# A change to a kernel

A Trainium2 kernel in raw Bass. Each change is traced through the code before it is run; then its result is given, and at the end why.

## The inputs

From the reference program:

~~~python
D_MODEL = 1024
BATCH = 1
SEQ = 1024
DEPTH = 1
HEAD_DIM = 64
NSA_HEADS = 4
NSA_KV_HEADS = 1
NSA_GROUP = NSA_HEADS // NSA_KV_HEADS
CMP_BLOCK = 32
CMP_STRIDE = 16
SEL_BLOCK = 32
SEL_TOPK = 4
WINDOW = 512
FORCE_SCORE = 1.0e4
S5_WIDTH = 256
S5_GROUP = 16
S5_GROUPS = S5_WIDTH // S5_GROUP
S5_STATE = 64
SB_HEADS = 4
D_FF = 2048
CONV_WIDTH = 3
Q_BLOCK = 128
NORM_EPS = 1e-6
NEG_INF = -1e30
N_BRANCHES = 3
NSA_Q = NSA_HEADS * HEAD_DIM
NSA_KV = NSA_KV_HEADS * HEAD_DIM
SB_WIDTH = SB_HEADS * HEAD_DIM
OFF_NSA_Q = 0
OFF_CMP = OFF_NSA_Q + NSA_Q
OFF_SEL = OFF_CMP + 2 * NSA_KV
OFF_WIN = OFF_SEL + 2 * NSA_KV
OFF_NSA_G = OFF_WIN + 2 * NSA_KV
OFF_S5 = OFF_NSA_G + NSA_HEADS * 3
OFF_SB = OFF_S5 + S5_WIDTH
OFF_MG = OFF_SB + 3 * SB_WIDTH
IN_COLS = OFF_MG + N_BRANCHES * D_MODEL
kernel_name = 'hybrid_nsa_s5_stickbreak_convffn'
~~~

The reference program's inputs, by name, type and shape:

~~~text
x: float32 [1, 1024, 1024]
norm_mix: float32 [1, 1024]
w_in: float32 [1, 1024, 4748]
nsa_q_gain: float32 [1, 64]
nsa_k_gain: float32 [1, 3, 64]
cmp_pe: float32 [1, 32, 64]
cmp_wk: float32 [1, 1, 32, 64, 64]
cmp_wv: float32 [1, 1, 32, 64, 64]
s5_a_re: float32 [1, 16, 64]
s5_a_im: float32 [1, 16, 64]
s5_log_dt: float32 [1, 16]
s5_b_re: float32 [1, 16, 64, 16]
s5_b_im: float32 [1, 16, 64, 16]
s5_c_re: float32 [1, 16, 16, 64]
s5_c_im: float32 [1, 16, 16, 64]
s5_d: float32 [1, 16, 16]
s5_w_glu: float32 [1, 256, 256]
w_br_nsa: float32 [1, 256, 1024]
w_br_s5: float32 [1, 256, 1024]
w_br_sb: float32 [1, 256, 1024]
w_out: float32 [1, 1024, 1024]
norm_ffn: float32 [1, 1024]
w_up: float32 [1, 1024, 4096]
conv_w: float32 [1, 3, 4096]
conv_b: float32 [1, 4096]
w_down: float32 [1, 2048, 1024]
~~~

## The kernel

This version passes the check below. Parts that the changes do not touch are left out, as marked.

~~~python
from contextlib import ExitStack
import concourse.bass as bass
from concourse import mybir
F32 = mybir.dt.float32
F32R = mybir.dt.float32r
BF16 = mybir.dt.bfloat16
I32 = mybir.dt.int32
ALU = mybir.AluOpType
ACT = mybir.ActivationFunctionType
AX = mybir.AxisListType
P = 128
D = 1024
L = 1024
KC = D // P
TB = L // P
HALF = 512
HD = 64
NH = 4
N_CMP = (L - 32) // 16 + 1
N_SEL = L // 32
TOPK = 4
FF = 2048
S5_CHUNK = 8
EPS = 1e-6
NEG = -1e30
FORCE = 1e4
SLOPES = [2.0 ** (-8.0 * (h + 1) / NH) for h in range(NH)]
SCALE = HD ** -0.5
GELU = ACT.Gelu_apprx_tanh
TWO_PI = 6.283185307179586
PI_A = 6.28125
PI_B = 0.0019350051879882812
PI_C = 3.0199159819567e-07
MAGIC = 12582912.0
OFF_Q, OFF_CMP, OFF_SEL, OFF_G, OFF_S5 = 0, 256, 384, 640, 652
OFF_SB, OFF_MG = 908, 1676
# ... lines 37 to 48 stand in the diff
PANELS += [("merge", (0, j)) for j in range(8)]
P_OUT = len(PANELS)
PANELS += [("out", (g, i)) for g in range(2) for i in range(4)]
# ... lines 52 to 60 stand in the diff
    ctx = ExitStack()
    with ctx:
        def sb(name, shape, dt=F32, at=ctx):
            return at.enter_context(nc.sbuf_tensor(name, shape, dt))
        def sem(name):
            return ctx.enter_context(nc.semaphore(name))
        ps = ctx.enter_context(nc.psum_tensor("ps", [P, 8, HALF], F32))
        hTh = sb("hTh", [P, KC, L], F32R)
        hTl = sb("hTl", [P, KC, L], F32R)
        raw = sb("raw", [P, 2, SLOT])
        wh = sb("wh", [P, 2, SLOT], F32R)
        wl = sb("wl", [P, 2, SLOT], F32R)
        zero1 = sb("zero1", [P, 1])
        ident = sb("ident", [P, P])
        ident16 = sb("ident16", [P, P], BF16)
        upper = sb("upper", [P, P])
        minus1 = sb("minus1", [P, P])
        strict = sb("strict", [P, P])
        diag_mask = sb("diag_mask", [P, P], BF16)
        edge_mask = sb("edge_mask", [P, P], BF16)
        diag_maskT = sb("diag_maskT", [P, P], BF16)
        edge_maskT = sb("edge_maskT", [P, P], BF16)
        cmp_mask = sb("cmp_mask", [P, TB, N_CMP], BF16)
        cmp_ok = sb("cmp_ok", [P, N_CMP])
        sel_m = sb("sel_m", [P, TB, N_SEL], BF16)
        sel_a = sb("sel_a", [P, TB, N_SEL], BF16)
        gain1 = sb("gain1", [P, KC])
        gain2 = sb("gain2", [P, KC])
        qgain = sb("qgain", [P, HD])
        kgain = sb("kgain", [P, 3, HD])
        peT = sb("peT", [P, 32])
        convw = sb("convw", [P, 3, 32])
        convb = sb("convb", [P, 32])
        rowss = sb("rowss", [P, 3, TB])
        gates = sb("gates", [P, TB, 12])
        small = sb("small", [P, 512])
        mix = ExitStack()
# ... lines 98 to 126 left out
        e_pow = [work0[:, 1024 * r:1024 * (r + 1)].rearrange("p (i m c) -> p i m c", i=8, m=8) for r in range(2)]
        x_st = [work0[:, 1024 * r:1024 * (r + 1)].rearrange("p (i j) -> p i j", i=8) for r in range(2)]
        c_pow = [work0[:, 2048 + 1024 * r:3072 + 1024 * r].rearrange("p (i m c) -> p i m c", i=8, m=8) for r in range(2)]
        mflat = mixT[:, :, :].rearrange("p a n -> p (a n)")
        mt = [mflat[:, 1024 * r:1024 * (r + 1)] for r in range(2)]
        dt4 = [mflat[:, 512 * r:512 * (r + 1)] for r in range(4)]
        def a3(o, n):
            return arena3[:, o:o + n]
        cT = [a3(0, 256), a3(256, 256)]
        cpack = [a3(512, 256), a3(768, 256)]
        b_bar = [a3(1024, 128), a3(1152, 128)]
        c_own = [a3(1280, 128), a3(1408, 128)]
        p_rev = [a3(1536 + 64 * i, 64).rearrange("p (i m) -> p i m", i=8) for i in range(2)]
        p_nat = [a3(1664 + 64 * i, 64).rearrange("p (i m) -> p i m", i=8) for i in range(2)]
        g_lag = a3(1792, 256)
        tab = [a3(2048 + 1024 * r, 1024).rearrange("p (i j) -> p i j", i=8) for r in range(2)]
        btmp = [a3(2048 + 128 * i, 128) for i in range(4)]
        craw = [a3(2560, 128), a3(2688, 128)]
        braw = [a3(2816, 128), a3(2944, 128)]
        def sm(i, n=8):
            return small[:, 8 * i:8 * i + n]
        def er(k, ri):
            return small[:, 352 + 80 * ri + 8 * k:360 + 80 * ri + 8 * k]
        a_pow = [[sm(27 + 2 * k), sm(28 + 2 * k)] for k in range(3)]
        mag8 = sm(33)
        row_even = small[:, 204:208]
        row_mask = small[:, 280:282]
        qS = arena1[:, 0:2048].rearrange("p (a n) -> p a n", a=2)
        kS = arena1[:, 2048:4096].rearrange("p (a n) -> p a n", a=2)
        vS = arena1[:, 4096:6144].rearrange("p (a n) -> p a n", a=8)
        work = [a3(512 * i, 512) for i in range(8)]
        zl, sp, lacc, wt = work[0:2], work[2:4], work[4:6], work[6:8]
        UNITS = [(h, q) for h2 in (0, 2) for q in range(2) for h in (h2, h2 + 1)]
        STEPS = []
        for g, (h, q) in enumerate(UNITS):
            for kb in range(4 * q + 3, -1, -1):
# ... lines 163 to 170 stand in the diff
        sq_tmp = arena1[:, 4096:6144]
        cmp_in = arena1[:, 0:32 * N_CMP].rearrange("p (l n) -> p l n", l=32)
        cmp_w = arena1[:, 2016:4064].rearrange("p (l e) -> p l e", l=32)
        q_tok = arena2[:, :].rearrange("p (t c) -> p t c", t=TB)
        kv_tok = a3(0, 2048).rearrange("p (t c) -> p t c", t=TB)
        kvcT = a3(2048, 1024)
        kcmpT, vcmp = a3(3072, 64), a3(3136, 64)
        NB = NH * N_CMP
        pcmp = arena2[:, 0:4 * NB].rearrange("p (n h c) -> p n h c", n=4, h=NH)
        pcT = [arena2[:, 1024:1536], arena2[:, 1536:2048]]
        wn = [arena2[:, 512 * i:512 * i + 512] for i in range(4)]
        php = a3(3200, 264).rearrange("p (n c) -> p n c", n=4)
        imp = a3(3464, 128).rearrange("p (n c) -> p n c", n=4)
        top8, tomark = a3(3592, 32), a3(3624, 32).rearrange("p (n c) -> p n c", n=4)
        mbias = a3(3656, 128).rearrange("p (n c) -> p n c", n=4)
        stat = [a3(3784 + 128 * i, 128).rearrange("p (h c) -> p h c", h=NH) for i in range(2)]
        score = small[:, 164:308].rearrange("p (n c) -> p n c", n=4)
        repl = small[:, 308:452].rearrange("p (n c) -> p n c", n=4)
        pmax = small[:, 452:468].rearrange("p (g h b) -> p g h b", g=2, h=NH)
        cmax, csum, rden, coef = small[:, 468:484], small[:, 484:500], small[:, 500:504], small[:, 504:508]
        gateT = merged[0:12, 6, :]
        kcn, kcsq = a3(3656, HD)[0:N_CMP], a3(3720, HD)[0:N_CMP]
        oacc = mixT[:, :, :].rearrange("p c l -> p (c l)").rearrange("p (n x) -> p n x", n=TB)
        th_s5, th_nsa = merged[:, 7, :], kvcT
        sems = {}
        def S(name):
            if name not in sems:
                sems[name] = sem(name)
            return sems[name]
        def n_prod(kind, arg):
            if kind == "col":
                return 2
            if kind == "row":
                return 1 if arg[1] == 0 else 4
            if kind == "gates":
                return 2
            if kind == "merge":
                return 4
            return 8 if arg[1] == 3 else 1
        def n_elem(kind):
            return {"col": 1024, "row": 1024, "gates": 96, "merge": 1280, "out": 1024}[kind]
        prod_after, n = [], 0
        for kind, arg in PANELS:
# ... lines 214 to 218 left out
        for p, (kind, arg) in enumerate(PANELS):
            per_slot[p % 2] += 32 if kind == "merge" else 16
# ... lines 221 to 278 left out
        def _(eng):
# ... lines 280 to 298 left out
            for p, (kind, arg) in enumerate(PANELS):
                if p >= 2:
                    eng.wait_ge(S("w_split"), p - 1)
# ... lines 302 to 305 left out
                                  w_in[0, :, arg:arg + P].rearrange("(k p) n -> p k n", p=P)).then_inc(landing, 16)
                elif kind == "row":
                    c0, i = arg
                    eng.dma_start(dst[:, 0:1024].rearrange("p (k n) -> p k n", k=4),
                                  w_in[0, i * 512:(i + 1) * 512, c0:c0 + 256].rearrange("(k p) n -> p k n", p=P)
                                  ).then_inc(landing, 16)
                elif kind == "gates":
                    eng.dma_start(dst[:, 0:96].rearrange("p (k n) -> p k n", k=KC),
                                  w_in[0, :, arg:arg + 12].rearrange("(k p) n -> p k n", p=P)).then_inc(landing, 16)
                elif kind == "merge":
                    b, j = arg
                    c0 = OFF_MG + b * D + j * P
                    eng.dma_start(dst[:, 0:1024].rearrange("p (k n) -> p k n", k=KC),
                                  w_in[0, :, c0:c0 + P].rearrange("(k p) n -> p k n", p=P)).then_inc(landing, 16)
                    eng.dma_start(dst[:, 1024:1280].rearrange("p (k n) -> p k n", k=2),
                                  w_mix[b][0, :, j * P:(j + 1) * P].rearrange("(k p) n -> p k n", p=P)
                                  ).then_inc(landing, 16)
                else:
                    g, i = arg
                    eng.dma_start(dst[:, 0:1024].rearrange("p (k n) -> p k n", k=2),
                                  w_out[0, i * 256:(i + 1) * 256, g * HALF:(g + 1) * HALF]
                                  .rearrange("(k p) n -> p k n", p=P)).then_inc(landing, 16)
                if p == 1:
                    load_x(range(4, TB))
                if p == 3:
                    load_constants()
                if p == 6:
                    eng.wait_ge(S("lag_read"), 1)
                    for m in range(S5_CHUNK):
                        eng.dma_start(lag_dram[:, :, S5_CHUNK - 1 - m, :],
                                      g_lag[16 * m:16 * m + 16, :].rearrange("p (g x) -> p g x", g=16)
                                      ).then_inc(S("lag_out"), 16)
                if p == 7:
                    eng.wait_ge(S("lag_out"), 16 * S5_CHUNK)
                    eng.wait_ge(S("toep_zero"), 1)
                    for r in range(S5_CHUNK):
                        eng.dma_start(toep[16 * r:16 * r + 16, :, 16 * r:P],
                                      lag_dram[:, :, 0:S5_CHUNK - r, :].rearrange("c g k x -> c g (k x)")
                                      ).then_inc(S("toep_in"), 16)
                if p == 9:
                    eng.wait_ge(S("s5_y_ps"), 4)
                    load(wglu.rearrange("p (k n) -> p k n", k=2), s5_w_glu[0].rearrange("(k p) n -> p k n", p=P), "wglu_in")
                if p == P_NSAPROJ:
                    eng.wait_ge(S("pv_done"), NS)
                    eng.dma_start(cmp_w[0:HD], cmp_wk[0, 0].rearrange("l d e -> d l e")).then_inc(S("cmpw_in"), 16)
                    eng.dma_start(cmp_w[HD:P], cmp_wv[0, 0].rearrange("l d e -> d l e")).then_inc(S("cmpw_in"), 16)
                if p == P_OUT + 1:
                    eng.wait_ge(S("mT_lo"), KC)
                    for hf in range(2):
                        eng.dma_start(merged[:, 4 * hf:4 * hf + 4, :],
                                      x[0, hf * HALF:(hf + 1) * HALF, :].rearrange("(t p) d -> p t d", p=P)
                                      ).then_inc(S("x_again"), 16)
            def load_up(j, k):
                eng.dma_start(raw[:, k, 0:1024].rearrange("p (k n) -> p k n", k=KC),
                              w_up[0, :, bass.ds(j * P + k * FF, P)].rearrange("(k p) n -> p k n", p=P)
                              ).then_inc(S(f"up_in{k}"), 16)
            for k in range(2):
                eng.wait_ge(S("w_split"), NP - 1 + k)
                load_up(0, k)
            eng.wait_ge(S("x2_part"), 16)
            for hf in range(2):
                eng.dma_start(x2_dram[hf * HALF:(hf + 1) * HALF, :].rearrange("(t p) d -> p t d", p=P),
                              merged[:, 4 * hf:4 * hf + 4, :]).then_inc(S("x2_saved"), 16)
            with eng.Fori(1, 16) as j:
                for k in range(2):
                    eng.wait_ge(S("up_split"), 2 * j + (k - 1))
                    load_up(j, k)
            for d in range(16):
                g, i = d // 8, d % 8
                if d < 2:
                    eng.wait_ge(S("up_split"), 31 + d)
                else:
                    eng.wait_ge(S("dn_split"), d - 1)
                eng.dma_start(raw[:, d % 2, 0:1024].rearrange("p (k n) -> p k n", k=2),
                              w_down[0, i * 256:(i + 1) * 256, g * HALF:(g + 1) * HALF]
                              .rearrange("(k p) n -> p k n", p=P)).then_inc(S(f"dn_in{d % 2}"), 16)
                if d == 3:
                    eng.wait_ge(S("act_done"), 16)
                    eng.wait_ge(S("x2_saved"), 32)
# ... lines 385 to 395 left out
        def _(eng):
# ... lines 397 to 413 left out
                eng.wait_ge(s_in, v_in)
                eng.tensor_tensor(wh[:, p, 0:n], raw[:, p, 0:n], zero1[:, 0:1].broadcast_to((P, n)),
                                  ALU.add).then_inc(s_hi[0], 1)
                eng.wait_ge(*s_hi)
                eng.tensor_tensor(wl[:, p, 0:n], raw[:, p, 0:n], wh[:, p, 0:n].bitcast(F32),
                                  ALU.subtract).then_inc(s_lo, 1)
            def split_panel(p):
                if p >= 2:
                    eng.wait_ge(S("prod"), prod_after[p - 2] + (p == 2))
                split(p % 2, n_elem(PANELS[p][0]), S(f"w_in{p % 2}"), landed[p], (S("w_hi"), p + 1), S("w_split"))
            split_panel(0)
            split_panel(1)
            then(eng.memset(upper[:, :], -1.0))
            select(upper[:, :], [[-1, P]], ALU.is_ge, 0.0, 0, 1)
            then(eng.memset(strict[:, :], 1.0))
            select(strict[:, :], [[1, P]], ALU.is_gt, 0.0, 0, -1)
            then(eng.memset(minus1[:, :], -1.0))
            then(eng.memset(diag_mask[:, :], 0.0))
            select(diag_mask[:, :], [[-1, P]], ALU.is_ge, NEG, 0, 1)
            then(eng.memset(edge_mask[:, :], 0.0))
            select(edge_mask[:, :], [[1, P]], ALU.is_gt, NEG, 0, -1)
            then(eng.memset(diag_maskT[:, :], 0.0))
            select(diag_maskT[:, :], [[1, P]], ALU.is_ge, NEG, 0, -1)
            then(eng.memset(edge_maskT[:, :], 0.0))
            select(edge_maskT[:, :], [[-1, P]], ALU.is_gt, NEG, 0, 1)
            then(eng.memset(cmp_mask[:, :, :], 0.0))
            select(cmp_mask[:, :, :], [[P, TB], [-16, N_CMP]], ALU.is_ge, NEG, -31, 1)
            then(eng.memset(cmp_ok[:, :], 1.0))
            select(cmp_ok[:, :], [[-16, N_CMP]], ALU.is_ge, 0.0, -31, 1)
            then(eng.memset(sel_m[:, :, :], 1.0))
            select(sel_m[:, :, :], [[P, TB], [-32, N_SEL]], ALU.is_ge, 0.0, -32, 1)
            then(eng.memset(sel_m[:, :, 0:1], 0.0))
            then(eng.memset(sel_a[:, :, :], 0.0))
            select(sel_a[:, :, :], [[P, TB], [-32, N_SEL]], ALU.is_ge, FORCE, -32, 1)
            select(sel_a[:, :, :], [[P, TB], [-32, N_SEL]], ALU.is_ge, -1.0, 0, 1)
            eng.memset(sel_a[:, :, 0:1], FORCE).then_inc(S("consts"), 1)
# ... lines 450 to 459 stand in the diff
            select(kwinT[64:96, :], [[0, L]], ALU.not_equal, 1.0, -1, 1)
            then(eng.iota(kselT[64:65, :], pattern=[[1, L]], base=0, channel_multiplier=0,
                          allow_small_or_imprecise_dtypes=True))
            then(eng.iota(kwinT[64:65, :], pattern=[[1, L]], base=0, channel_multiplier=0,
                          allow_small_or_imprecise_dtypes=True))
            then(eng.memset(kselT[96:P, :], 1.0))
            select(kselT[96:P, :], [[1, L]], ALU.is_ge, 0.0, 0, -32)
            select(kselT[96:P, :], [[-1, L]], ALU.is_ge, 0.0, 31, 32)
            then(eng.memset(php, 0.0))
            for i in range(4):
                then(eng.memset(score[:, :, 32 + i:33 + i], -2.0 - i))
                then(eng.memset(tomark[:, :, 4 + i:5 + i], -2.0 - i))
            for i in range(2):
                then(eng.memset(stat[i], 0.0))
                for h in range(NH):
                    then(eng.memset(stat[i][:, h, 0:1], SLOPES[h]))
            eng.wait_ge(S("kT_ps"), 4)
            then(eng.memset(kv_tok[:, :, 128:129], 1.0))
            then(eng.memset(kv_tok[:, :, 191:192], 1.0))
            then(eng.iota(kcmpT[64:65, 0:N_CMP], pattern=[[16, N_CMP]], base=31, channel_multiplier=0,
                          allow_small_or_imprecise_dtypes=True))
            eng.wait_ge(S("cmp_done"), 2)
            then(eng.memset(qT[64:P, :, :, :], 0.0))
            for h in range(NH):
# ... lines 484 to 490 stand in the diff
                split(k, 1024, S(f"up_in{k}"), 16, (S("up_hi"), k + 1), S("up_split"))
            with eng.Fori(1, 16) as j:
                for k in range(2):
                    eng.wait_ge(S("up_done"), 2 * j + (k - 1))
                    split(k, 1024, S(f"up_in{k}"), 16 * j + 16, (S("up_hi"), 2 * j + (k + 1)), S("up_split"))
            for d in range(16):
                if d < 2:
                    eng.wait_ge(S("up_done"), 31 + d)
                else:
                    dn_consumed(eng, d - 2)
                split(d % 2, 1024, S(f"dn_in{d % 2}"), 16 * (d // 2 + 1), (S("dn_hi"), d + 1), S("dn_split"))
        @block.tensor
        def _(eng):
            mm = eng.matmul
            def mm3(out_, ah, al, bh, bl, first, last):
                mm(out_, ah, bh, start=first, stop=False, skip_group_check=True)
                mm(out_, ah, bl, start=False, stop=False, skip_group_check=True)
                return mm(out_, al, bh, start=False, stop=last, skip_group_check=True)
            def norm_transposes(tag, hf):
                eng.wait_ge(S("ident_ready"), 1)
                for c in range(KC):
                    g = hf * KC + c
                    if g >= 8:
                        eng.wait_ge(S(tag + "lo"), g - 3)
                    elif tag == "n2":
                        eng.wait_ge(S("x2_part"), TB + g + 1)
                    for k in range(4):
                        t = 4 * hf + k
                        eng.wait_ge(S(tag + "xn"), t + 1)
                        ins = eng.transpose(ps[:, n_bank(g), k * P:(k + 1) * P],
                                            xn[t % 6][:, c * P:(c + 1) * P], ident[:, :])
                    ins.then_inc(S(tag + "ps"), 1)
            def panel_ready(p):
                eng.wait_ge(S("w_split"), p + 1)
            def col_half(p, hf, bank, part=None):
                s = p % 2
# ... lines 527 to 552 left out
            def merge_piece(q, piece):
                p = merge_panel(q)
                s = p % 2
                b0 = 4 if q < 6 else 0
                if piece < 2:
                    panel_ready(p)
                    if q == 0:
                        eng.wait_ge(S("glu_sig"), 4)
                    else:
                        eng.wait_ge(S("th_done"), 2 * (q - 1) + piece + 1)
                    col_half(p, piece, b0 + piece)
                    return
                if q % 8 == 0:
                    eng.wait_ge(S("br_ready"), 2 * (q // 8 + 1))
                for hf in range(2):
                    if q == 0:
                        eng.wait_ge(S("glu_sig"), 4)
                    elif q == 16:
                        eng.wait_ge(S("br_read"), 32)
                        eng.wait_ge(S("on_read"), 2 * TB)
                    else:
                        eng.wait_ge(S("br_read"), 2 * (q - 1) + hf + 1)
                    for k in range(2):
                        w = slice(1024 + k * P, 1024 + (k + 1) * P)
                        t = slice(hf * HALF, (hf + 1) * HALF)
                        ins = mm3(ps[:, b0 + 2 + hf, :], wh[:, s, w], wl[:, s, w], br_h[:, k, t], br_l[:, k, t],
                                  k == 0, k == 1)
                    ins.then_inc(S("prod"), 1)
# ... lines 581 to 698 left out
                    eng.wait_ge(S("w_exp"), c - 2)
                mm(ps[:, c % 3, c0:HALF], kS[r, h // 2, kb * P:(kb + 1) * P],
                   qS[r, h // 2, q * HALF + c0:(q + 1) * HALF], start=True, stop=True).then_inc(S("z_ready"), 1)
            def sb_r(c):
                g, h, q, kb, c0, first, last = STEPS[c]
                eng.wait_ge(S("sp_ready"), c + 1)
                ins = mm(ps[:, c % 3, c0:HALF], upper[:, :], sp[c % 2][:, c0:HALF],
                         start=False, stop=True, skip_group_check=True)
                if not first:
                    eng.wait_ge(S("lacc_ready"), c - g)
                    k = (4 * q + 3 - kb) % 2
                    ins = mm(ps[:, c % 3, c0:HALF], minus1[:, :], lacc[k][:, c0:HALF],
                             start=False, stop=True, skip_group_check=True)
                ins.then_inc(S("r_ready"), 1)
            def sb_pv(c):
                g, h, q, kb, c0, first, last = STEPS[c]
                eng.wait_ge(S("w_ready"), c + 1)
                if first and g >= 2:
                    eng.wait_ge(S("o_read"), g - 1)
                mm(ps[64 * (h % 2):64 * (h % 2) + 64, 3, c0:HALF], vS[:, kb, h * HD:(h + 1) * HD],
                   wt[c % 2][:, c0:HALF], start=first, stop=last, skip_group_check=True).then_inc(S("pv_done"), 1)
            eng.wait_ge(S("consts"), 1)
            for c in range(0, NS + 4, 2):
                for i in (c, c + 1):
                    if i < NS:
                        sb_z(i)
                if 1 <= c <= NS:
                    sb_r(c - 1)
                for i in (c - 3, c - 2):
                    if 0 <= i < NS:
                        sb_pv(i)
                if c < NS:
                    sb_r(c)
                if c == S5_OUT:
                    s5_outputs()
                if c == S5_Y:
# ... lines 735 to 745 stand in the diff
                eng.wait_ge(S("w_exp"), NS)
                col_half(p, hf, hf)
            def q_bank(b):
                if b < 2:
                    eng.wait_ge(S("main_free"), 17 + b)
                else:
                    eng.wait_ge(S("o_read"), 8)
            row_panels(p + 1, q_bank)
            row_panels(p + 3, lambda b: eng.wait_ge(S("main_free"), 19 + b))
            panel_ready(p + 5)
            for hf in range(2):
                eng.wait_ge(S("main_free"), 23 + hf)
                for kc in range(KC):
                    w = slice(kc * 12, kc * 12 + 12)
                    t = slice(hf * HALF, (hf + 1) * HALF)
# ... lines 761 to 767 stand in the diff
            for tb in range(TB):
                ins = eng.transpose(ps[:, 0, tb * 12:tb * 12 + 12], gateT[:, tb * P:(tb + 1) * P], ident[0:12, 0:12])
            ins.then_inc(S("gate_ps"), 1)
            eng.wait_ge(S("k_normed"), 1)
            eng.wait_ge(S("br_read"), 12)
            for b in range(4):
                for k in range(4):
                    t, c0 = 4 * (b % 2) + k, 128 * (b // 2)
                    ins = eng.transpose(ps[0:HD, 4 + b, k * P:(k + 1) * P], kv_tok[:, t, c0:c0 + HD], ident[:, :])
                ins.then_inc(S("kT_ps"), 1)
            eng.wait_ge(S("cmpw_in"), 32)
            eng.wait_ge(S("cmp_in"), 1)
            for b in range(2):
                r = slice(64 * b, 64 * b + 64)
                if b == 0:
                    eng.wait_ge(S("gates_ready"), 1)
                else:
                    eng.wait_ge(S("main_free"), 24)
                for l in range(32):
                    ins = mm(ps[0:N_CMP, b, 0:HD], cmp_in[r, l, :], cmp_w[r, l, :], start=l == 0, stop=l == 31)
                ins.then_inc(S("cmp_done"), 1)
            eng.wait_ge(S("kcmp_normed"), 1)
            eng.wait_ge(S("main_free"), 25)
            eng.transpose(ps[0:HD, 2, 0:N_CMP], kcn, ident[0:N_CMP, 0:N_CMP]
                          ).then_inc(S("kcmpT_ps"), 1)
            def fill(k):
                q, r = 6 + k // 10, k % 10
                p = merge_panel(q)
                if r < 8:
                    hf = r // 4
                    if r == 0:
                        panel_ready(p)
                    if r % 4 == 0:
                        if q == 6:
                            eng.wait_ge(S("cmp_read"), 1 + hf)
                        else:
# ... lines 804 to 954 left out
            for q in range(16, 24):
                for piece in range(3):
                    merge_piece(q, piece)
# ... lines 958 to 1028 left out
        def _(eng):
# ... lines 1030 to 1110 left out
            def merge_gate(q, hf):
                p = merge_panel(q)
                th = th_s5 if q < 7 else th_nsa
                eng.wait_ge(S("prod"), prod_before(p) + hf + 1)
                if 1 <= q <= 8:
                    eng.wait_ge(S("br_read"), 2 * (q - 1) + hf + 1)
                elif q > 8:
                    eng.wait_ge(S("merge_done"), 2 * (q - 9) + hf + 1)
                eng.activation(th[:, hf * HALF:(hf + 1) * HALF], ps[:, hf + (4 if q < 6 else 0), :], ACT.Tanh, scale=0.5
                               ).then_inc(S("th_done"), 1)
            def sb_logs(cs):
                for f in range(3):
                    for c in cs:
                        c0 = STEPS[c][4]
                        a = zl[c % 2][:, c0:HALF]
                        if f == 0:
                            eng.wait_ge(S("z_ready"), c + 1)
                            if c >= 2:
                                eng.wait_ge(S("sp_ready"), c - 1)
                            eng.activation(a, ps[:, c % 3, c0:HALF], ACT.Abs).then_inc(S("abs_done"), 1)
                        elif f == 1:
                            eng.wait_ge(S("abs_done"), c + 1)
                            eng.activation(a, a, ACT.Exp, scale=-1.0).then_inc(S("zexp_done"), 1)
                        else:
                            eng.wait_ge(S("zexp_done"), c + 1)
                            eng.activation(a, a, ACT.Ln, bias=1.0).then_inc(S("l_ready"), 1)
            def sb_weight(c):
                c0 = STEPS[c][4]
                eng.wait_ge(S("r_ready"), c + 1)
                if c >= 2:
                    eng.wait_ge(S("pv_done"), c - 1)
                eng.activation(wt[c % 2][:, c0:HALF], ps[:, c % 3, c0:HALF], ACT.Exp).then_inc(S("w_exp"), 1)
            eng.wait_ge(S("x_ready"), 2)
            for c in range(0, NS + 2, 2):
                if c < NS:
                    sb_logs((c, c + 1))
                for i in (c - 1, c):
                    if 0 <= i < NS:
                        sb_weight(i)
                if c == S5_Y + 2:
                    for m in range(2):
                        eng.wait_ge(S("y_read"), 2 * m + 2)
                        eng.activation(mixT[:, m, :], mixT[:, m, :], GELU).then_inc(S("yg_ready"), 1)
                if c == S5_GLU:
# ... lines 1155 to 1170 stand in the diff
            eng.activation(small[0:N_CMP, 162:163], small[0:N_CMP, 161:162], ACT.Sqrt).then_inc(S("kc_rt"), 1)
            for op in PLAN:
                kind, n = op[0], op[1]
                if kind == "fill" and n % 10 in (3, 7):
                    merge_gate(6 + n // 10, n % 10 // 4)
                elif kind == "q" and n % 2:
                    eng.wait_ge(S("q_ps"), n + 1)
                    eng.wait_ge(S("cmp_done"), 2)
                    eng.activation(qT[0:HD, n, :, :].rearrange("p h q -> p (h q)"), ps[0:HD, 4 + n % 4, :], ACT.Copy
                                   ).then_inc(S("q_odd"), 1)
                elif kind == "half":
                    eng.wait_ge(S("pc_sub"), n + 1)
                    flat = arena2[:, 0:4 * NB]
                    eng.activation(flat, flat, ACT.Exp).then_inc(S("pc_exp"), 1)
                elif kind == "pc":
                    eng.wait_ge(S("pc_fill"), n + 1)
                    if n >= 2:
                        eng.wait_ge(S("pvc_done"), n - 1)
                    i = n + n // 4
                    eng.activation(pcT[n % 2][0:N_CMP, :], ps[0:N_CMP, 4 + i % 2, :], ACT.Copy
                                   ).then_inc(S("pcT_read"), 1)
                elif kind == "stat":
                    eng.wait_ge(S("t6_fill"), t6[op] + 1)
                    eng.activation(qT[64:96, n, :, :].rearrange("p h q -> p (h q)"), ps[64:96, 6, :], ACT.Copy
                                   ).then_inc(S("stat_read"), 1)
                elif kind == "st":
                    eng.wait_ge(S("st_fill"), n + 1)
                    if n >= 4:
                        eng.wait_ge(S("pv_nsa"), n - 3)
                    else:
                        eng.wait_ge(S("pvc_done"), TB)
                    eng.activation(wn[n % 4], ps[:, 4 + n % 2, :], ACT.Exp).then_inc(S("st_exp"), 1)
            for q in range(16, 24):
                for hf in range(2):
                    merge_gate(q, hf)
            eng.wait_ge(S("prod"), prod_after[P_OUT - 1])
# ... lines 1207 to 1243 left out
        def _(eng):
# ... lines 1245 to 1476 left out
            def merge(q, halves=(0, 1)):
                p = merge_panel(q)
                th = th_s5 if q < 7 else th_nsa
                for hf in halves:
                    t = slice(hf * HALF, (hf + 1) * HALF)
                    bank = 2 if 8 <= q < 16 else 6 + hf if q < 6 else 2 + hf
                    eng.wait_ge(S("th_done"), 2 * q + hf + 1)
                    eng.wait_ge(S("prod"), prod_before(p) + hf + 3)
                    dst = merged[:, q % 8, t] if q < 8 else th[:, t]
                    stt(dst, th[:, t], 1.0, ps[:, bank, :], ALU.add, ALU.mult).then_inc(S("br_read"), 1)
                    if q >= 8:
                        eng.wait_ge(S("br_read"), 2 * q + hf + 1)
                        tt(merged[:, q % 8, t], merged[:, q % 8, t], th[:, t], ALU.add
                           ).then_inc(S("merge_done"), 1)
# ... lines 1491 to 1515 left out
                if u == 0:
                    ins = eng.tensor_copy(nxt[:, c0:HALF], a[:, c0:HALF])
                else:
                    ins = tt(nxt[:, c0:HALF], lacc[u % 2][:, c0:HALF], a[:, c0:HALF], ALU.add)
                ins.then_inc(S("lacc_ready"), 1)
                eng.wait_ge(S("lacc_ready"), c + 1 - g)
            def sb_clip(c):
                g, h, q, kb, c0, first, last = STEPS[c]
                w = wt[c % 2]
                eng.wait_ge(S("w_exp"), c + 1)
                if kb >= 4 * q:
                    ins = stt(w[:, c0:c0 + P], w[:, c0:c0 + P], 1.0, strict[:, :], ALU.min, ALU.mult)
                    if c0 + P < HALF:
                        ins = ts(w[:, c0 + P:HALF], w[:, c0 + P:HALF], 1.0, None, ALU.min)
                else:
                    ins = ts(w[:, :], w[:, :], 1.0, None, ALU.min)
                ins.then_inc(S("w_ready"), 1)
            def sb_o(c):
                g, h, q = STEPS[c][:3]
                r = slice(64 * (h % 2), 64 * (h % 2) + 64)
                eng.wait_ge(S("pv_done"), c + 1)
                dst = qS if g < 2 else mixT
                eng.tensor_copy(dst[r, h // 2, q * HALF:(q + 1) * HALF], ps[r, 3, :]).then_inc(S("o_read"), 1)
            for c in range(0, NS + 4, 2):
                for i in (c, c + 1):
                    if i < NS:
                        sb_softplus(i)
                for i in (c, c + 1):
                    if i < NS:
                        sb_sum(i)
                    if 1 <= i <= NS:
                        sb_clip(i - 1)
                if c >= 3 and STEPS[c - 3][6]:
                    sb_o(c - 3)
                if c == S5_OUT + 2:
                    y_evac()
                if c == S5_Y + 2:
# ... lines 1553 to 1560 stand in the diff
                     [0 if m < 18 else 1 if m < 22 else 2])
                if m == 17:
                    eng.wait_ge(S("const_in"), 16 * 9)
                    eng.wait_ge(S("main_free"), 18)
                    for b in range(2):
                        ins = tt(cmp_in[:, 16 * b:16 * b + 16, :],
                                 kvcT.rearrange("p (n l) -> p l n", l=16)[:, :, b:b + N_CMP],
                                 over(peT[:, 16 * b:16 * b + 16].unsqueeze(2), (P, 16, N_CMP)), ALU.add)
                    ins.then_inc(S("cmp_in"), 1)
            qv = q_tok.rearrange("p t (h d) -> p (t h) d", h=NH)
            kvv = kv_tok.rearrange("p t (b d) -> p t b d", b=4)[:, :, 0:4:2, :]
            sqq = sq_tmp.rearrange("p (a d) -> p a d", d=HD)
            sqk = sq_tmp[:, 0:1024].rearrange("p (t b d) -> p t b d", t=TB, b=2)
            eng.wait_ge(S("main_free"), 26)
            then(tt(sqk, kvv, kvv, ALU.mult))
            then(eng.tensor_reduce(small[:, 32:48], sq_tmp[:, 0:1024].rearrange("p (a d) -> p a d", d=HD), AX.X, ALU.add))
            then(tt(sqq, qv, qv, ALU.mult))
            eng.tensor_reduce(small[:, 0:32], sqq, AX.X, ALU.add).then_inc(S("normed"), 1)
            eng.wait_ge(S("normed"), 1)
            ts(small[:, 0:48], small[:, 0:48], 1.0 / HD, EPS, ALU.mult, ALU.add).then_inc(S("qk_ms"), 1)
            eng.wait_ge(S("qk_rt"), 1)
            then(eng.reciprocal(small[:, 96:144], small[:, 48:96]))
            then(ts(small[:, 96:128], small[:, 96:128], SCALE, None, ALU.mult))
            rk = small[:, 128:144].rearrange("p (t b o) -> p t b o", t=TB, o=1)
            then(tt(kvv, kvv, over(rk, (P, TB, 2, HD)), ALU.mult))
# ... lines 1586 to 1592 stand in the diff
            for b in range(4):
                eng.wait_ge(S("kT_ps"), b + 1)
                dst = kselT if b < 2 else kwinT
                eng.tensor_copy(dst[0:HD, (b % 2) * HALF:(b % 2 + 1) * HALF], ps[0:HD, 4 + b, :]
                                ).then_inc(S("kT_read"), 1)
            eng.wait_ge(S("cmp_done"), 1)
            eng.tensor_copy(kcn, ps[0:N_CMP, 0, 0:HD]).then_inc(S("cmp_read"), 1)
            eng.wait_ge(S("cmp_read"), 1)
            then(tt(kcsq, kcn, kcn, ALU.mult))
            then(eng.tensor_reduce(small[0:N_CMP, 160:161], kcsq, AX.X, ALU.add))
            ts(small[0:N_CMP, 161:162], small[0:N_CMP, 160:161], 1.0 / HD, EPS, ALU.mult, ALU.add).then_inc(S("kc_ms"), 1)
            eng.wait_ge(S("cmp_done"), 2)
            eng.tensor_copy(vcmp[0:N_CMP, :], ps[0:N_CMP, 1, 0:HD]).then_inc(S("cmp_read"), 1)
            eng.wait_ge(S("kc_rt"), 1)
            then(eng.reciprocal(small[0:N_CMP, 163:164], small[0:N_CMP, 162:163]))
            stt(kcn, kcn, small[0:N_CMP, 163:164], kgain[0:N_CMP, 0, :], ALU.mult, ALU.mult).then_inc(S("kcmp_normed"), 1)
            eng.wait_ge(S("kcmpT_ps"), 1)
            eng.tensor_copy(kcmpT[0:HD, 0:N_CMP], ps[0:HD, 2, 0:N_CMP]).then_inc(S("kcmp_read"), 1)
            eng.wait_ge(S("gates_ready"), 1)
            def compressed(hb):
                eng.wait_ge(S("nsa_consts"), 1)
                if hb:
                    eng.wait_ge(S("pc_fill"), 4)
                for i in range(2):
                    m = 4 * hb + 2 * i
                    eng.wait_ge(S("cs_fill"), hb + 1)
                    for r in range(2):
                        ins = tt(pcmp[:, 2 * i + r], ps[:, 4 + 2 * hb + i, r * NB:(r + 1) * NB]
                                 .rearrange("p (h c) -> p h c", h=NH),
                                 over(cmp_mask[:, m + r, :].unsqueeze(1), (P, NH, N_CMP)), ALU.add)
                    ins.then_inc(S("cs_read"), 1)
                eng.wait_ge(S("cs_read"), 2 * hb + 2)
                pc3 = pcmp.rearrange("p n h c -> p (n h) c")
                then(eng.tensor_reduce(cmax, pc3, AX.X, ALU.max, negate=True))
                tt(pc3, pc3, over(cmax.unsqueeze(2), (P, 16, N_CMP)), ALU.add).then_inc(S("pc_sub"), 1)
                eng.wait_ge(S("pc_exp"), hb + 1)
                then(eng.tensor_reduce(csum, pc3, AX.X, ALU.add))
# ... lines 1630 to 1675 left out
            for op in PLAN:
                kind, n = op[0], op[1]
                if kind == "fill" and n % 10 >= 8:
                    merge(6 + n // 10, (n % 10 - 8,))
# ... lines 1680 to 1712 left out
            eng.wait_ge(S("prod"), prod_after[P_SBMERGE + 7])
# ... lines 1714 to 1718 left out
            for q in range(16, 24):
                merge(q)
# ... lines 1721 to 1793 left out
~~~

## The check

Each version is built for the chip and then run in the instruction-level simulator with its race detector on. The run must end, and the outputs must be finite and agree with the reference within bounds. A version can fail by a data race, a semaphore race, a deadlock, NaN or inf, wrong values, a read of memory that it has not written, or a refusal by the build. The simulator fills memory that was never written with NaN and refuses most reads of bytes that still belong to an earlier tile.

## Change 1, to the kernel above

~~~diff
--- before.py
+++ after.py
@@ -37,12 +37,11 @@
 PANELS = [("col", OFF_S5), ("col", OFF_S5 + P)]
 PANELS += [("col", OFF_SB + P * i) for i in range(4)]
 PANELS += [("row", (OFF_SB + 512, 0)), ("row", (OFF_SB + 512, 1))]
-P_S5MERGE = len(PANELS)
-PANELS += [("merge", (1, j)) for j in range(4)]
 P_NSAPROJ = len(PANELS)
 PANELS += [("col", OFF_CMP), ("row", (OFF_Q, 0)), ("row", (OFF_Q, 1)),
            ("row", (OFF_SEL, 0)), ("row", (OFF_SEL, 1)), ("gates", OFF_G)]
-PANELS += [("merge", (1, j)) for j in range(4, 8)]
+P_S5MERGE = len(PANELS)
+PANELS += [("merge", (1, j)) for j in range(8)]
 P_SBMERGE = len(PANELS)
 PANELS += [("merge", (2, j)) for j in range(8)]
 P_NSAMERGE = len(PANELS)
@@ -52,9 +51,7 @@
 NP = len(PANELS)
 SLOT = 1280
 def merge_panel(q):
-    if q < 8:
-        return P_S5MERGE + q if q < 4 else P_NSAPROJ + 6 + q - 4
-    return (P_SBMERGE if q < 16 else P_NSAMERGE) + q % 8
+    return (P_S5MERGE if q < 8 else P_SBMERGE if q < 16 else P_NSAMERGE) + q % 8
 def program(nc, x, norm_mix, w_in, nsa_q_gain, nsa_k_gain, cmp_pe, cmp_wk, cmp_wv,
             s5_a_re, s5_a_im, s5_log_dt, s5_b_re, s5_b_im, s5_c_re, s5_c_im, s5_d, s5_w_glu,
             w_br_nsa, w_br_s5, w_br_sb, w_out, norm_ffn, w_up, conv_w, conv_b, w_down, out, x2_dram):
@@ -163,8 +160,6 @@
                 STEPS.append((g, h, q, kb, max(0, kb - 4 * q) * P, kb == 4 * q + 3, kb == 0))
         NS = len(STEPS)
         S5_OUT, S5_Y, S5_GLU = 0, 6, 10
-        GATES_AT = {14 + 6 * q: q for q in range(4)}
-        BRANCH_AT = {16 + 6 * q: q for q in range(4)}
         qT = arena1[:, 0:4096].rearrange("p (n h q) -> p n h q", n=TB, h=NH)
         kselT = arena1[:, 4096:5120]
         kwinT = arena1[:, 5120:6144]
@@ -450,10 +445,10 @@
             split_panel(2)
             eng.wait_ge(S("n1xn"), TB)
             eng.memset(s5w[:, 4096:6144], 0.0).then_inc(S("toep_zero"), 1)
-            for p in range(3, P_NSAPROJ + 10):
+            for p in range(3, P_NSAPROJ + 14):
                 split_panel(p)
             eng.wait_ge(S("normed"), 1)
-            eng.wait_ge(S("w_split"), P_NSAPROJ + 10)
+            eng.wait_ge(S("w_split"), P_NSAPROJ + 14)
             then(eng.memset(kselT[64:P, :], 0.0))
             then(eng.memset(kwinT[64:96, :], 0.0))
             select(kselT[64:96, :], [[0, L]], ALU.not_equal, 1.0, -2, 1)
@@ -484,7 +479,7 @@
                 then(eng.memset(qT[64:65, :, h, :], SLOPES[h]))
             eng.memset(zero1[:, :], 0.0).then_inc(S("nsa_consts"), 1)
             eng.wait_ge(S("nsa_consts"), 1)
-            for p in range(P_NSAPROJ + 10, NP):
+            for p in range(P_NSAPROJ + 14, NP):
                 split_panel(p)
             for k in range(2):
                 eng.wait_ge(S("prod"), prod_after[NP - 2 + k])
@@ -735,11 +730,6 @@
                     y_transposes()
                 if c == S5_GLU:
                     glu()
-                if c in GATES_AT:
-                    merge_piece(GATES_AT[c], 0)
-                    merge_piece(GATES_AT[c], 1)
-                if c in BRANCH_AT:
-                    merge_piece(BRANCH_AT[c], 2)
             p = P_NSAPROJ
             panel_ready(p)
             for hf in range(2):
@@ -761,7 +751,7 @@
                     ins = mm3(ps[0:12, hf, :], wh[:, (p + 5) % 2, w], wl[:, (p + 5) % 2, w],
                               hTh[:, kc, t], hTl[:, kc, t], kc == 0, kc == KC - 1)
                 ins.then_inc(S("prod"), 1)
-            for q in range(4, 6):
+            for q in range(6):
                 for piece in range(3):
                     merge_piece(q, piece)
             eng.wait_ge(S("gateT"), 2)
@@ -1155,16 +1145,13 @@
                     for k in range(4):
                         eng.wait_ge(S("glu_ps"), k + 1)
                         eng.activation(gl[k], ps[:, 4 + k, :], ACT.Sigmoid).then_inc(S("glu_sig"), 1)
-                if c in GATES_AT:
-                    merge_gate(GATES_AT[c], 0)
-                    merge_gate(GATES_AT[c], 1)
             eng.wait_ge(S("qk_ms"), 1)
             eng.activation(small[:, 48:96], small[:, 0:48], ACT.Sqrt).then_inc(S("qk_rt"), 1)
             eng.wait_ge(S("prod"), prod_after[P_NSAPROJ + 5])
             for hf in range(2):
                 eng.activation(gateT[:, hf * HALF:(hf + 1) * HALF], ps[0:12, hf, :], ACT.Sigmoid
                                ).then_inc(S("gateT"), 1)
-            for q in range(4, 6):
+            for q in range(6):
                 for hf in range(2):
                     merge_gate(q, hf)
             eng.wait_ge(S("kc_ms"), 1)
@@ -1553,8 +1540,6 @@
                     y_skip()
                 if c == S5_GLU + 2:
                     s5_glu()
-                if c in BRANCH_AT:
-                    merge(BRANCH_AT[c])
             for m in range(16, 26):
                 p = P_NSAPROJ
                 evac(m, [prod_before(p) + m - 15, prod_before(p + 2) + m - 17, prod_before(p + 4) + m - 21]
@@ -1586,7 +1571,7 @@
             tt(kvv, kvv, over(kgain[:, 1:3, :].unsqueeze(1), (P, TB, 2, HD)), ALU.mult).then_inc(S("k_normed"), 1)
             then(tt(qv, qv, over(small[:, 96:128].unsqueeze(2), (P, 32, HD)), ALU.mult))
             tt(qv, qv, over(qgain[:, :].unsqueeze(1), (P, 32, HD)), ALU.mult).then_inc(S("q_normed"), 1)
-            for q in range(4, 6):
+            for q in range(6):
                 merge(q)
             eng.wait_ge(S("gate_ps"), 1)
             eng.tensor_copy(gates[:, :, :].rearrange("p a b -> p (a b)"), ps[:, 0, 0:96]).then_inc(S("gates_ready"), 1)
~~~

### Trace

1. Hunks in order.
   - PANELS: the four early merge panels move behind the NSA projection panels, so `P_NSAPROJ` and `P_S5MERGE` change.
   - `merge_panel`: one formula for q < 8.
   - `GATES_AT` and `BRANCH_AT` are removed.
   - Splitting engine: `P_NSAPROJ + 10` becomes `+ 14` in two loops and one `w_split` wait.
   - Tensor: `merge_piece` for q 0..3 leaves the stick-breaking loop and joins `range(6)` (banks 4 to 7).
   - Scalar: `merge_gate` for q 0..3 moves likewise (`th_done`).
   - Vector: `merge` for q 0..3 moves likewise (`br_read`).

2. Panel numbers by hand. S5 columns are 0 and 1, SB columns 2 to 5, SB rows 6 and 7.
   - Before: S5 merges q 0..3 at 8..11, `P_NSAPROJ` = 12 (panels 12..17), merges q 4..7 at 18..21, `P_SBMERGE` = 22.
   - After: `P_NSAPROJ` = 8 (panels 8..13), `P_S5MERGE` = 14 (panels 14..21), `P_SBMERGE` = 22.

   `merge_panel(0)` = 14, `merge_panel(5)` = 19, `merge_panel(7)` = 21, `merge_panel(8)` = 22. All agree with the list.

3. Do the splitting loops still cover every panel once? `range(3, P_NSAPROJ + 14)` is 3..21, as 12 + 10 gave before. The second loop begins at 22. The wait `w_split` >= 22 is unchanged in value. `split_panel(21)` waits for the products of panel 19, which is q = 5, and the tensor queue issues q 0..5 before it needs anything behind that wait. This count is consistent.

4. Does the product order match the new panel order? The tensor queue takes the SB panels, then panels `p`, `p + 1`, `p + 3` and `p + 5` with p = 8, then `for q in range(6)` on panels 14..19. `prod_before` is indexed by panel, so the counts follow the list. The vector line `evac(m, [prod_before(p) + m - 15, ...` uses p = 8 with the same relative offsets. The body of `prod_before` is left out, but these callers are coherent with it being a running sum over PANELS.

5. Waits that leave with the removed blocks. Tensor q = 0 still carries `eng.wait_ge(S("glu_sig"), 4)`, and the branch piece keeps `br_ready` >= 2. In `merge_gate`, q >= 1 keeps `br_read`. Vector `merge` keeps `th_done` and `prod`. The banks are unchanged: `b0 = 4 if q < 6`, so gates use 4 and 5 and branches use 6 and 7. Tensor afterwards waits `br_read` >= 12 before the kT transposes into banks 4 to 7, which is six merges of two halves. Nothing among these moved waits is lost.

6. Could the three compute engines block each other in the new place? Scalar does `qk_rt`, then `gateT`, then the gates of q 0..5. Vector produces `qk_ms`, consumes `qk_rt`, gives `k_normed` and `q_normed`, then merges q 0..5. Tensor merges q 0..5 before it waits on `gateT` and `k_normed`. Tensor needs `th_done` from scalar and `br_read` from vector, and neither of those waits on anything tensor does later. `gateT` is `merged[0:12, 6, :]` and `th_s5` is `merged[:, 7, :]`, so merges 0..5 write other slices. No cycle arises from this move.

7. The panel number also steers the loading queue, whose code is not in the diff. Its special cases include fixed numbers (1, 3, 6, 7, 9) and `P_NSAPROJ`:
   - `if p == 9:` then `eng.wait_ge(S("s5_y_ps"), 4)` and `load(wglu..., s5_w_glu[0]..., "wglu_in")`.
   - `if p == P_NSAPROJ:` then `eng.wait_ge(S("pv_done"), NS)` and the two `cmp_w` loads.

   Before, the wglu load came at p = 9 and the `pv_done` wait at p = 12. After, the `pv_done` wait stands at p = 8 and the wglu load at p = 9. The two have swapped order on one queue.

8. Is the wait at p = 8 reachable without wglu? NS: there are eight UNITS, four with q = 0 (kb 3..0, 4 steps) and four with q = 1 (kb 7..0, 8 steps). NS = 16 + 32 = 48. So the queue stands at `pv_done` >= 48 after it has issued panel 8.

9. What does tensor need to reach 48? `sb_pv(c)` gives one `pv_done` each. The loop runs c = 0, 2, ..., 50 and does i in (c - 3, c - 2).
   - First trips: c = 0 gives none, c = 2 gives i = 0.
   - At c = 10 the trip issues i = 7 and 8, so `pv_done` can reach 9.
   - The last trip, c = 50, gives i = 47 and only then the count 48.

   In trip c = 10, after those, stands `if c == S5_GLU: glu()` with S5_GLU = 10.

10. Does `glu()` depend on the wglu load? Its body is left out. Scalar, however, waits `glu_ps` for k + 1 = 1..4 before four Sigmoid activations of banks 4 to 7, so `glu()` is the product with the GLU weights. The only printed write of `wglu` is the load counted by `wglu_in`; the consumer here likely waits on that count. The base version passes the race detector with this DMA, so some wait must order the read after the load. Where exactly that wait sits is not printed, but any such wait lies on the path to `glu_ps`.

11. Does another path free it? `load` is called inside the loading queue's own loop and the `pv_done` wait precedes it there. The Trainium skill states that DMA engines do not wait on semaphores and that the wait happens on the issuing sequencer, so everything later on that sequencer is held. The cycle is: loading queue at p = 8 waits for `pv_done` 48; `pv_done` stays at about 9 because tensor is held in `glu()` at c = 10; `glu()` needs wglu; wglu is issued at p = 9.

12. Might the earlier special cases at p = 6 and 7 matter first? They keep their numbers and precede the merges in both versions, so the lag and Toeplitz loads still happen. The y products are issued at c = S5_Y = 6, before the block. `s5_y_ps` would be satisfied, but its waiter at p = 9 is never reached.

13. Remaining place: the `cmp_w` load itself. It writes `arena1[:, 2016:4064]`, overlapping `qS` and `kS`, and the `pv_done` wait still guards that, so there is no race there. That guard is exactly what holds the queue.

14. Weighing. Panel counts, banks and moved waits agree. The swap of the `pv_done` wait and the wglu load is certain on every schedule, since both sit in program order on one queue. The remaining uncertainty is the unprinted body of `glu()`. The forecast is a hang, with the loading queue at `pv_done` and tensor at the GLU product.

Verdict before the run: it deadlocks (chance of passing: 4 in 100).

### Result

The version deadlocked.

~~~text
DeadlockException: Deadlock detected!
simulate(): machine quiescent with 11 timeline(s) still parked — deadlock:
  Core 0: SP waits for PE, PE waits for SP.
  The program has branches, so an instruction said to be still to come may never run.
  Core 0: SP is stuck at I-106 (DMACopy, kernel.py:345): pv_done (Sem117) is 9 and must be >= 48. PE I-1731 (Matmult, kernel.py:713) would add 1, but comes 13 instructions after I-1710, where PE is stuck; 38 more instructions would add to it.
  Core 0: PE is stuck at I-1710 (EventSemaphore, just before kernel.py:674): wglu_in (Sem120) is 0 and must be >= 16. SP I-111 (DMACopy, kernel.py:283) would add 16, but comes 3 instructions after I-106, where SP is stuck.
  Core 0: PL is stuck at I-418 (TensorTensor, kernel.py:410): w_in1 (Sem106) is 64 and must be >= 80. SP I-109 (DMACopy, kernel.py:304) would add 16, but comes 2 instructions after I-106, where SP is stuck; 30 more instructions would add to it.
  Core 0: DVE is stuck at I-9311 (EventSemaphore, just before kernel.py:1487): 
~~~

## Trying a fix

Step 11 found this cycle: SP at I-106 has `pv_done` 9 of 48, PE at I-1710 has `wglu_in` 0 of 16, and SP's I-111 stands behind I-106. The repair must issue the `wglu` load before the `pv_done` wait; `P_NSAPROJ` as its condition does so.

~~~diff
--- before.py
+++ after.py
@@ -338,5 +338,5 @@
                                       lag_dram[:, :, 0:S5_CHUNK - r, :].rearrange("c g k x -> c g (k x)")
                                       ).then_inc(S("toep_in"), 16)
-                if p == 9:
+                if p == P_NSAPROJ:
                     eng.wait_ge(S("s5_y_ps"), 4)
                     load(wglu.rearrange("p (k n) -> p k n", k=2), s5_w_glu[0].rearrange("(k p) n -> p k n", p=P), "wglu_in")
~~~

Both blocks now run at panel 8, the `wglu` block first in the text, so its DMA is issued before the wait for 48. Its guard `s5_y_ps` >= 4 needs only the Toeplitz loads of p = 7 and work before `glu()`. Panels 9 and later are used after the stick-breaking loop. The load now follows `w_split` >= 7 instead of 8, but `s5_y_ps` likely covers that. The remaining risk is a fault in the moved merges that the hang hid. Chance of passing: 88 in 100.

The patched version passed the check.

The pass shows that issuing the `wglu` load before the `pv_done` wait cures the hang, and that the moved merges hide no second fault from the check; the patched version was not run on a chip. The patch cures the fault and keeps the whole change. Panels 9 and later still stand behind the wait for `pv_done` 48, as in the failing version. What `s5_y_ps` needs and covers was guessed from left-out lines.

## Why change 1 failed

The rule comes from the code and the message: an increment queued behind a wait on its own queue cannot satisfy a chain that this wait depends on. A chip would hang as well: the Trainium skill puts the DMA's semaphore wait on the issuing sequencer and lists unsatisfiable waits as a cause of hangs. In the first kernel the load at p = 9 came before the wait at p = 12.

The trace in hindsight. The forecast was right, and by the real cause. Step 7 decided it by setting the fixed 9 against the new `P_NSAPROJ` of 8; steps 9 and 11 closed the cycle. Recounted, the deciding numbers of steps 2, 8 and 9 hold.

Steps 10 and 11 inferred that `glu()` is held by the `wglu` load, its body being left out; the result bears this out, with PE waiting on `wglu_in` while `pv_done` is 9, though line 674, where PE stands, is among the left-out lines. Step 12's claim that the y products come at c = 6 is not supported: the printed call there is `y_transposes()`, while `s5_outputs()` stands at c = S5_OUT = 0, and the printed calls do not show which one raises `s5_y_ps`. Step 4 likewise leaned on the unseen body of `prod_before`; the patched version's pass agrees with its reading.

To carry over. When a list of panels is reordered, evaluate every special case of the loading loop, fixed indices and named ones alike, under the new numbers. Check that no wait now precedes, on the same queue, a load that the awaited engine, or an engine it waits for, needs first.
